# A change to a kernel

A Trainium2 kernel in Tile. Each change is traced through the code before it is run; then its result is given, and at the end why.

## The inputs

From the reference program:

~~~python
D_MODEL = 1024
BATCH = 1
SEQ = 256
DEPTH = 2
PLE_DIM = 256
BLOCK_Q = 128
DIFF_HEADS = 4
DIFF_DK = 64
DIFF_DV = 2 * DIFF_DK
RET_HEADS = 4
RET_DK = 64
RET_DV = 128
RET_CHUNK = 128
FOX_HEADS = 16
FOX_DH = D_MODEL // FOX_HEADS
REL_BUCKETS = 32
REL_MAX_DIST = 128
N_GROUPS = 4
EXPERTS_PER_GROUP = 4
N_EXPERTS = N_GROUPS * EXPERTS_PER_GROUP
TOP_K = 2
D_FF_EXPERT = D_MODEL // 2
DEEPNORM_ALPHA = (2 * DEPTH) ** 0.25
DEEPNORM_BETA = (8 * DEPTH) ** -0.25
LN_EPS = 1e-5
ROPE_BASE = 10000.0
A_QK = DIFF_HEADS * 2 * DIFF_DK
A_V = DIFF_HEADS * DIFF_DV
B_QK = RET_HEADS * RET_DK
B_V = RET_HEADS * RET_DV
EVEN_IN = 2 * A_QK + A_V + 2 * B_QK + 2 * B_V
EVEN_OUT = A_V + B_V
ODD_IN = 3 * FOX_HEADS * FOX_DH + FOX_HEADS
kernel_name = "hybrid_diffattn_retnet_fox_groupmoe"
~~~

The reference program's inputs, by name, type and shape:

~~~text
x: float32 [1, 256, 1024]
p: float32 [2, 1, 256, 256]
rel_bias: float32 [32, 4]
router_w: float32 [1024, 16]
even_w_in: float32 [1, 1024, 3072]
even_w_out: float32 [1, 1024, 1024]
even_lambda: float32 [1, 4, 64]
even_diff_norm: float32 [1, 128]
even_ret_norm: float32 [1, 128]
odd_w_in: float32 [1, 1024, 3088]
odd_b_forget: float32 [1, 16]
odd_w_out: float32 [1, 1024, 1024]
ln_mix_g: float32 [2, 1024]
ln_mix_b: float32 [2, 1024]
ln_ffn_g: float32 [2, 1024]
ln_ffn_b: float32 [2, 1024]
moe_w_gate: float32 [2, 16, 1024, 512]
moe_w_up: float32 [2, 16, 1024, 512]
moe_w_down: float32 [2, 16, 512, 1024]
ple_proj: float32 [2, 256, 1024]
ple_gate: float32 [2, 1024, 1024]
~~~

## The kernel

This version passes the check below. Parts that the changes do not touch are left out, as marked.

~~~python
import math
from contextlib import ExitStack
import numpy as np
import concourse.bass as bass
import concourse.tile as tile
from concourse import mybir
from concourse._compat import with_exitstack
F32 = mybir.dt.float32
FR = mybir.dt.float32r
BF = mybir.dt.bfloat16
I32 = mybir.dt.int32
U32 = mybir.dt.uint32
AF = mybir.ActivationFunctionType
OP = mybir.AluOpType
AX = mybir.AxisListType
D = 1024
S = 256
FF = 512
NE = 16
CAP = 64
ALPHA = 4.0 ** 0.25
EPS = 1e-5
LAM_INIT = 0.8 - 0.6 * math.exp(-0.3 * 0)
NEG = -1e30
DEPTH = 2
def moe_steps(l):
    out = []
    for p in range(8):
        out.append([(n, l, e, kh) for n in ("g", "u") for kh in range(2) for e in (2 * p, 2 * p + 1)])
        if p:
            out.append([("d", l, e, fh) for fh in range(2) for e in (2 * p - 2, 2 * p - 1)])
        if p == 6:
            out.append([("pp", l)])
    out.append([("d", l, e, fh) for fh in range(2) for e in (14, 15)])
    return [c for s in out for c in s]
# ... lines 36 to 42 left out
            def qk(g):
                return [("oqk", g, kh) for kh in range(2)]
            def v(h):
                return [("ov", h, kh) for kh in range(2)]
# ... lines 47 to 51 left out
PLAN = plan()
AT = {k: i for i, k in enumerate(PLAN)}
NCHUNK = len(PLAN)
def piece(inp, key):
    n = key[0]
    def kn(w, k0, c0, nk=4, nc=512):
        return w[k0 * 128:(k0 + nk) * 128, c0:c0 + nc].reshape(nk, 128, nc).transpose(1, 0, 2)
# ... lines 59 to 78 left out
def t5_buckets():
    d = np.maximum(np.arange(256), 1).astype(np.float32)
    large = 16 + (np.log(d / np.float32(16)) / np.float32(math.log(8)) * np.float32(16)).astype(np.int32)
    large = np.minimum(large, 31)
    dist = np.arange(256)
    return np.where(dist < 16, dist, large)
C_ID, C_TRI, C_ONE, C_STR, C_SL, C_I16, C_W4, C_AI, C_CT, C_ST, C_J, C_END = (
    0, 128, 256, 384, 512, 576, 592, 596, 724, 852, 980, 1108)
# ... lines 87 to 117 left out
P_MG, P_MB, P_FG, P_FB, P_DG, P_RG, P_RW, P_WF, P_END = 0, 16, 32, 48, 64, 65, 66, 194, 322
def params(inp):
    p = np.zeros((128, P_END), np.float32)
    def col(a):
        return a.reshape(2, 8, 128).transpose(2, 0, 1).reshape(128, 16)
# ... lines 123 to 132 left out
def trunk(ctx: ExitStack, tc, w, xT_d, pT_d, prm_d, rows_d, rb_d, cst_d, e_d, dt_d, out):
    nc = tc.nc
    PE, ACT, DVE, POOL = nc.tensor, nc.scalar, nc.vector, nc.gpsimd
    const = ctx.enter_context(tc.tile_pool(name="const", bufs=1))
    big = ctx.enter_context(tc.tile_pool(name="big", bufs=1))
    wp = ctx.enter_context(tc.tile_pool(name="wp", bufs=NBUF))
    wsp = ctx.enter_context(tc.tile_pool(name="wsp", bufs=NSPL))
    small = ctx.enter_context(tc.tile_pool(name="small", bufs=2))
    psum = ctx.enter_context(tc.tile_pool(name="psum", bufs=4, space=bass.MemoryType.PSUM))
    dram = ctx.enter_context(tc.tile_pool(name="dram", bufs=1, space=bass.MemoryType.DRAM))
    def bank(tag, dt=F32):
        return psum.tile([128, 512], dt, name=tag, tag=tag)
    ahead = {}
    pos = [0]
    def fetch(n=1):
        for _ in range(n):
            i = pos[0]
            if i >= NCHUNK:
                return
            t = wp.tile([128, 2048], F32, name="wt", tag="wt")
            nc.sync.dma_start(out=t, in_=w[i])
            ahead[PLAN[i]] = t
            pos[0] += 1
    def take(*key, n=512):
        while key not in ahead:
            fetch()
        return ahead.pop(key).rearrange("p (k n) -> p k n", n=n)
    cst = const.tile([128, C_END], F32, name="cst")
    prm = const.tile([128, P_END], F32, name="prm")
    def slot(i, name, dt=F32, shape=(128, 8, S)):
        return big.tile(list(shape), dt, name=name, tag=f"s{i}")
    x0 = slot(4, "x0")
    for k in range(4):
        nc.sync.dma_start(out=x0[:, 2 * k:2 * k + 2, :], in_=xT_d[:, 2 * k:2 * k + 2, :])
        if k == 0:
            fetch(1)
    nc.scalar.dma_start(out=cst, in_=cst_d)
    nc.scalar.dma_start(out=prm, in_=prm_d)
    ident = cst[:, C_ID:C_ID + 128]
    trione = cst[:, C_TRI:C_TRI + 256]
    ones = cst[:, C_ONE:C_ONE + 128]
    strict = cst[:, C_STR:C_STR + 128]
    slots = cst[:, C_SL:C_SL + 64]
    i16 = cst[:, C_I16:C_I16 + 16]
    w4 = cst[:, C_W4:C_W4 + 4]
    aident = cst[:, C_AI:C_AI + 128]
    rw = prm[:, P_RW:P_RW + 128].rearrange("p (k e) -> p k e", k=8)
    wf = prm[:, P_WF:P_WF + 128].rearrange("p (k e) -> p k e", k=8)
    identr = const.tile([128, 128], FR, name="identr")
    POOL.tensor_copy(identr, ident)
    mhalf = const.tile([128, 8], F32, name="mhalf")
    POOL.memset(mhalf, -0.5)
    def rsqrt(out_, in_):
        POOL.tensor_tensor(out_, in_, mhalf[:, 0:in_.shape[-1]], op=OP.pow)
    def split(hi, lo, src):
        ACT.activation(hi, src, AF.Copy)
        DVE.tensor_tensor(lo, src, hi, op=OP.subtract)
    def wsplit(wt, j, n=512):
        src = wt.rearrange("p k n -> p (k n)")[:, j * 1024:(j + 1) * 1024]
        hi = wsp.tile([128, 1024], FR, name="whi", tag="whi")
        lo = wsp.tile([128, 1024], FR, name="wlo", tag="wlo")
        split(hi, lo, src)
        return [t.rearrange("p (k n) -> p k n", n=n) for t in (hi, lo)]
    def mm3(o, wa, wb, start, stop):
        for i, (p, q) in enumerate(((0, 0), (1, 0), (0, 1))):
            PE.matmul(o, lhsT=wa[p], rhs=wb[q], start=start and i == 0, stop=stop and i == 2, skip_group_check=True)
    def proj_T(banks, wts, x2, nblk):
        for u in range(4):
            w2 = wsplit(wts[u // 2], u % 2)
            for kk in range(2):
                k = 2 * u + kk
                for b in range(nblk):
                    o = banks[b // 2].rearrange("p (b t) -> p b t", b=2)[:, b % 2, :]
                    mm3(o, [t[:, kk, b * 128:(b + 1) * 128] for t in w2], [t[:, k, :] for t in x2],
                        k == 0 and b % 2 == 0, k == 7)
    def proj_tok(banks, wts, x2):
        for u in range(4):
            w2 = wsplit(wts[u // 2], u % 2)
            for kk in range(2):
                k = 2 * u + kk
                for tt in range(2):
                    mm3(banks[tt], [t[:, k, tt * 128:(tt + 1) * 128] for t in x2], [t[:, kk, :] for t in w2],
                        k == 0, k == 7)
    def norm_stats(banks2, name):
        st = small.tile([128, 2, 6], F32, name=name + "st")
        for i in range(2):
            DVE.bn_stats(st[:, i, :], banks2[i])
        mv = small.tile([128, 2], F32, name=name + "mv")
        DVE.bn_aggr(mv, st)
        ve = small.tile([128, 1], F32, name=name + "ve")
        DVE.tensor_scalar(ve, mv[:, 1:2], EPS / ALPHA ** 2, None, op0=OP.add)
        rs = small.tile([128, 1], F32, name=name + "rs")
        rsqrt(rs, ve)
        return mv[:, 0:1], rs
    def layer_norm_T(acc, dst, g0, b0, tok, parts=None):
        for tt in range(2):
            mu, rs = norm_stats(acc[tt], "ln")
            for nh in range(2):
                DVE.tensor_scalar(tok[:, tt, nh * 512:(nh + 1) * 512], acc[tt][nh], mu, rs,
                                  op0=OP.subtract, op1=OP.mult)
        for kb in range(4):
            pt = bank("w").rearrange("p (b t) -> p b t", b=2)
            for b in range(2):
                for tt in range(2):
                    k = 2 * kb + b
                    PE.transpose(pt[:, b, tt * 128:(tt + 1) * 128], tok[:, tt, k * 128:(k + 1) * 128], ident)
            for b in range(2):
                k = 2 * kb + b
                ACT.activation(dst[:, k, :], pt[:, b, :], AF.Identity, bias=prm[:, b0 + k:b0 + k + 1],
                               scale=prm[:, g0 + k:g0 + k + 1])
                if parts:
                    DVE.tensor_copy(parts[0][:, k, :], dst[:, k, :])
                    DVE.tensor_tensor(parts[1][:, k, :], dst[:, k, :], parts[0][:, k, :], op=OP.subtract)
    def even(x2, y2, acc):
        with ExitStack() as es:
            one = es.enter_context(tc.tile_pool(name="ev1", bufs=1))
            two = es.enter_context(tc.tile_pool(name="ev2", bufs=2))
# ... lines 250 to 253 left out
            rb = one.tile([33, 4], F32, name="rb")
# ... lines 255 to 257 left out
            dt = one.tile([128, 4, 256], F32, name="dt")
            nc.scalar.dma_start(out=dt.rearrange("p h t -> p (h t)"), in_=dt_d)
            lsum = one.tile([128, 2], F32, name="lsum")
            lscr = one.tile([128, 64], F32, name="lscr")
# ... lines 262 to 265 left out
            lexp = one.tile([128, 2], F32, name="lexp")
            ACT.activation(lexp, lsum, AF.Exp)
            nlam = one.tile([128, 1], F32, name="nlam")
# ... lines 269 to 272 left out
            for dst, c0 in ((qaT, 0), (kaT, 512)):
# ... lines 274 to 279 left out
                if c0 == 0:
# ... lines 281 to 284 left out
                    scr = dram.tile([4, 384], F32, name="scr")
# ... lines 286 to 290 left out
            bias = one.tile([128, 4, 384], F32, name="bias")
            for i in range(2):
                o = bank("w")
                PE.matmul(o, lhsT=cst[:, C_J:C_J + 128], rhs=brev[:, 2 * i:2 * i + 2, :].rearrange("p h k -> p (h k)"),
                          start=True, stop=True)
                o = o.rearrange("p (h k) -> p h k", h=2)
                DVE.tensor_copy(bias[:, 2 * i:2 * i + 2, 0:256], o)
                DVE.tensor_copy(bias[:, 2 * i:2 * i + 2, 256:384], o[:, :, 128:256])
            apT = {}
            def a_scores(h):
                t = two.tile([128, 2, 384], F32, name="t")
                for c in range(2):
                    s = bank("w")
                    r = slice(c * 64, c * 64 + 64)
                    PE.matmul(s[:, 0:256], lhsT=qaT[r, h, 128:256], rhs=kaT[r, h, :], start=True, stop=True)
                    PE.matmul(s[:, 256:384], lhsT=qaT[r, h, 0:128], rhs=kaT[r, h, 0:128], start=True, stop=True)
                    DVE.tensor_tensor(t[:, c, :], s[:, 0:384], bias[:, h, :], op=OP.add)
                nm = two.tile([128, 2, 2], F32, name="nm")
                DVE.tensor_reduce(nm[:, 1, :], t[:, :, 0:256], axis=AX.X, op=OP.max, negate=True)
                DVE.tensor_reduce(nm[:, 0, :], t[:, :, 256:384], axis=AX.X, op=OP.max, negate=True)
                rs = two.tile([128, 2, 2], F32, name="rs")
                for tt, c0, c1 in ((1, 0, 256), (0, 256, 384)):
                    for c in range(2):
                        ACT.activation(t[:, c, c0:c1], t[:, c, c0:c1], AF.Exp, bias=nm[:, tt, c:c + 1],
                                       accum_out=rs[:, tt, c:c + 1])
                ri = two.tile([128, 2, 2], F32, name="ri", bufs=4)
                DVE.reciprocal(ri, rs)
                co = two.tile([128, 2], F32, name="co")
                DVE.scalar_tensor_tensor(co, rs[:, :, 0], nlam, ri[:, :, 1], op0=OP.mult, op1=OP.mult)
                ap = two.tile([128, 384], F32, name="ap")
                for tt, c0, c1 in ((1, 0, 256), (0, 256, 384)):
                    DVE.scalar_tensor_tensor(ap[:, c0:c1], t[:, 1, c0:c1], co[:, tt:tt + 1], t[:, 0, c0:c1],
                                             op0=OP.mult, op1=OP.add)
                pt = bank("w")
                PE.transpose(pt[:, 0:128], ap[:, 256:384], ident)
                PE.transpose(pt[:, 128:256], ap[:, 0:128], ident)
                PE.transpose(pt[:, 256:384], ap[:, 128:256], ident)
                aT = two.tile([128, 384], F32, name="aT", bufs=4)
                ACT.activation(aT, pt[:, 0:384], AF.Copy)
                apT[h] = (aT, ri)
            def tok(c0):
                wts = [take("ein", c0, kh) for kh in range(2)]
                bk = [bank("acc") for _ in range(2)]
                proj_tok(bk, wts, x2)
                return bk
            a_scores(0)
            qk = tok(1536)
            a_scores(1)
            rot = slot(3, "rot", shape=(128, 4, 512))
            for tt in range(2):
                q3 = qk[tt].rearrange("p (h d) -> p h d", d=64)
                ctb = cst[:, C_CT + 64 * tt:C_CT + 64 * tt + 64]
                stb = cst[:, C_ST + 64 * tt:C_ST + 64 * tt + 64]
                DVE.tensor_tensor(rot[:, tt, :].rearrange("p (h d) -> p h d", d=64), q3,
                                  ctb[:, None, :].to_broadcast([128, 8, 64]), op=OP.mult)
                sw = rot[:, 2 + tt, :].rearrange("p (h d) -> p h d", d=64)
                for i in range(2):
                    DVE.tensor_tensor(sw[:, :, 32 * i:32 * i + 32], q3[:, :, 32 - 32 * i:64 - 32 * i],
                                      stb[:, None, 32 * i:32 * i + 32].to_broadcast([128, 8, 32]), op=OP.mult)
                DVE.tensor_tensor(rot[:, tt, :], rot[:, tt, :], sw.rearrange("p h d -> p (h d)"), op=OP.add)
            va = tok(1024)
            va_sb = one.tile([128, 2, 512], F32, name="va_sb")
            for tt in range(2):
                ACT.activation(va_sb[:, tt, :], va[tt], AF.Copy)
            a_scores(2)
            qkT = one.tile([128, 4, 256], F32, name="qkT")
            for i in range(2):
                pt = bank("w").rearrange("p (b t) -> p b t", b=2)
                for b in range(2):
                    for tt in range(2):
                        c = (2 * i + b) * 128
                        PE.transpose(pt[:, b, tt * 128:(tt + 1) * 128], rot[:, tt, c:c + 128], ident)
                ACT.activation(qkT[:, 2 * i:2 * i + 2, :], pt, AF.Copy)
            vb = tok(2048)
            vb_sb = one.tile([128, 2, 512], F32, name="vb_sb")
            for tt in range(2):
                ACT.activation(vb_sb[:, tt, :], vb[tt], AF.Copy)
            a_scores(3)
            sT = one.tile([128, 4, 384], F32, name="sT")
            for h in range(4):
                r = slice((h % 2) * 64, (h % 2) * 64 + 64)
                s = bank("w")
                PE.matmul(s[:, 0:256], lhsT=qkT[r, 2 + h // 2, 0:128], rhs=qkT[r, h // 2, :], start=True, stop=True)
                PE.matmul(s[:, 256:384], lhsT=qkT[r, 2 + h // 2, 128:256], rhs=qkT[r, h // 2, 128:256],
                          start=True, stop=True)
                DVE.tensor_tensor(sT[:, h, 0:256], s[:, 0:256], dt[:, h, :], op=OP.mult)
                DVE.tensor_tensor(sT[:, h, 256:384], s[:, 256:384], dt[:, h, 0:128], op=OP.mult)
            gb = tok(2560)
            sg = one.tile([128, 2, 512], F32, name="sg")
            for tt in range(2):
                ACT.activation(sg[:, tt, :], gb[tt], AF.Silu)
            def pv(src, v, tt, h, o):
                q = slice(h * 128, (h + 1) * 128)
                PE.matmul(o[:, q], lhsT=src[:, tt * 128:(tt + 1) * 128], rhs=v[:, 0, q], start=True, stop=tt == 0)
                if tt:
                    PE.matmul(o[:, q], lhsT=src[:, 256:384], rhs=v[:, 1, q], start=False, stop=True)
            yh, yl = slot(2, "yh", FR), slot(3, "yl", FR)
            y2.extend((yh, yl))
            gs = one.tile([128, 2], F32, name="gs")
            DVE.tensor_scalar(gs[:, 0:1], prm[:, P_DG:P_DG + 1], (1.0 - LAM_INIT) / ALPHA, None, op0=OP.mult)
            DVE.tensor_scalar(gs[:, 1:2], prm[:, P_RG:P_RG + 1], 1.0 / ALPHA, None, op0=OP.mult)
            def to_yT(src, k0, g, tt):
                pt = bank("w").rearrange("p (b t) -> p b t", b=4)
                for h in range(4):
                    PE.transpose(pt[:, h, :], src[:, h * 128:(h + 1) * 128], ident)
                c = slice(tt * 128, (tt + 1) * 128)
                ACT.activation(yh[:, k0:k0 + 4, c], pt, AF.Copy, scale=g)
                DVE.scalar_tensor_tensor(yl[:, k0:k0 + 4, c], pt, g, yh[:, k0:k0 + 4, c],
                                         op0=OP.mult, op1=OP.subtract)
            for tt in range(2):
# ... lines 401 to 403 left out
                ms = two.tile([128, 4], F32, name="ms")
                sq = two.tile([128, 128], F32, name="sq")
                for h in range(4):
                    ACT.activation(sq, o[:, h * 128:(h + 1) * 128], AF.Square, accum_out=ms[:, h:h + 1])
                ra = two.tile([128, 4], F32, name="ra")
                for h in range(4):
                    DVE.tensor_copy(ra[:, h:h + 1], apT[h][1][:, tt, 0:1])
                v = two.tile([128, 4], F32, name="v")
# ... lines 412 to 414 left out
                sc = two.tile([128, 4], F32, name="sc")
                rsqrt(sc, v)
                DVE.tensor_tensor(sc, sc, ra, op=OP.mult)
                y = two.tile([128, 512], F32, name="ya")
# ... lines 419 to 421 left out
            for tt in range(2):
# ... lines 423 to 425 left out
                st = two.tile([128, 4, 6], F32, name="bst")
                mv = two.tile([128, 4, 2], F32, name="bmv")
# ... lines 428 to 430 left out
                v = two.tile([128, 4], F32, name="bv")
                DVE.tensor_scalar(v, mv[:, :, 1], EPS, None, op0=OP.add)
                sc = two.tile([128, 4], F32, name="bsc")
                rsqrt(sc, v)
                y = two.tile([128, 512], F32, name="ya")
# ... lines 436 to 441 left out
            out_proj(0, x2, y2, acc)
    def out_proj(l, x2, y2, acc):
        for tt in range(2):
            acc.append([bank("acc") for _ in range(2)])
        for tt in range(2):
            for k in range(8):
                for i in range(2):
                    PE.matmul(acc[tt][k // 4][:, (k % 4) * 128:(k % 4 + 1) * 128],
                              lhsT=x2[i][:, k, tt * 128:(tt + 1) * 128], rhs=identr,
                              start=k % 4 == 0 and i == 0, stop=False, skip_group_check=True)
        for kh in range(2):
            for nh in range(2):
                wt = take("wo", l, kh, nh)
                for u in range(2):
                    w2 = wsplit(wt, u)
                    for tt in range(2):
                        for kk in range(2):
                            k = 4 * kh + 2 * u + kk
                            mm3(acc[tt][nh], [t[:, k, tt * 128:(tt + 1) * 128] for t in y2],
                                [t[:, kk, :] for t in w2], False, k == 7)
    def odd(x2, y2, acc):
        with ExitStack() as es:
            one = es.enter_context(tc.tile_pool(name="od1", bufs=1))
            two = es.enter_context(tc.tile_pool(name="od2", bufs=2))
            bf_row = one.tile([128, 16], F32, name="bf_row")
            nc.scalar.dma_start(out=bf_row, in_=bass.AP(tensor=rows_d.tensor, offset=rows_d.offset + 256,
                                                        ap=[[0, 128], [1, 16]]))
            identb = one.tile([128, 128], BF, name="identb")
            POOL.tensor_copy(identb, ident)
            negm = one.tile([128, 128], BF, name="negm")
            POOL.tensor_scalar(negm, strict, NEG, None, op0=OP.mult)
            sel = one.tile([96, 16, 128], BF, name="sel")
            POOL.tensor_copy(sel[0:64], cst[0:64, C_ID:C_ID + 16][:, :, None].to_broadcast([64, 16, 128]))
            for i in (1, 2):
                POOL.tensor_copy(sel[32 * i:32 * i + 32], cst[32 * i:32 * i + 32, C_ID + 32 * i:C_ID + 32 * i + 16]
                                 [:, :, None].to_broadcast([32, 16, 128]))
            zf = bank("w").rearrange("p (t e) -> p t e", t=2)
            for tt in range(2):
                for k in range(8):
                    for i in range(2):
                        PE.matmul(zf[:, tt, 0:16], lhsT=x2[i][:, k, tt * 128:(tt + 1) * 128].bitcast(F32),
                                  rhs=wf[:, k, :], start=k == 0 and i == 0, stop=k == 7 and i == 1)
            z = one.tile([128, 2, 16], F32, name="z")
            DVE.tensor_tensor(z, zf[:, :, 0:16], bf_row[:, None, :].to_broadcast([128, 2, 16]), op=OP.add)
            az = one.tile([128, 2, 16], F32, name="az")
            ACT.activation(az, z, AF.Abs)
            ACT.activation(az, az, AF.Exp, scale=-1.0)
            ACT.activation(az, az, AF.Ln, bias=1.0)
            lf = one.tile([128, 2, 96], F32, name="lf")
            POOL.memset(lf, 0.0)
            for i in range(3):
                DVE.scalar_tensor_tensor(lf[:, :, 32 * i:32 * i + 16], z, 0.0, az, op0=OP.min, op1=OP.subtract)
            pc = bank("w")
            PE.matmul(pc[0:96, 0:256], lhsT=lf[:, 0, :], rhs=trione, start=True, stop=False, skip_group_check=True)
            PE.matmul(pc[0:96, 128:256], lhsT=lf[:, 1, :], rhs=trione[:, 0:128], start=False, stop=True,
                      skip_group_check=True)
            cum3 = one.tile([96, 256], BF, name="cum3")
            res = one.tile([96, 256], F32, name="res")
            part = one.tile([96, 256], BF, name="part")
            ACT.activation(res, pc[0:96, 0:256], AF.Copy, scale=-1.0)
            DVE.tensor_copy(cum3, res)
            for i in (1, 2):
                DVE.tensor_copy(part, res)
# ... lines 505 to 510 left out
            def values(vh):
                wts = [take("ov", vh, kh) for kh in range(2)]
                bk = [bank("acc") for _ in range(2)]
                proj_tok(bk, wts, x2)
                v_sb[vh] = vv[:, 2 * vh:2 * vh + 2, :]
                for tt in range(2):
                    ACT.activation(v_sb[vh][:, tt, :], bk[tt], AF.Copy)
            def qk_proj(g):
                wts = [take("oqk", g, kh) for kh in range(2)]
                bk = [bank("acc") for _ in range(2)]
                proj_T(bk, wts, x2, 4)
                q = two.tile([128, 2, 256], F32, name="qT")
                k = two.tile([128, 2, 256], F32, name="kT")
                ACT.activation(q.rearrange("p b t -> p (b t)"), bk[0], AF.Copy, scale=0.125)
                ACT.activation(k.rearrange("p b t -> p (b t)"), bk[1], AF.Copy)
                return q, k
            def scores(g, b, q, k):
                sb = [bank("w") for _ in range(2)]
                for i in range(2):
                    r = slice(64 * i, 64 * i + 64)
                    PE.matmul(sb[i][:, 0:256], lhsT=q[r, b, 128:256], rhs=k[r, b, :], start=True, stop=False,
                              skip_group_check=True)
                    PE.matmul(sb[i][:, 256:384], lhsT=q[r, b, 0:128], rhs=k[r, b, 0:128], start=False, stop=False,
                              skip_group_check=True)
                ps = []
                for i in range(2):
                    h = 4 * g + 2 * b + i
                    s = sb[i]
                    PE.matmul(s[:, 0:256], lhsT=sel[:, h, :], rhs=cum3, start=False, stop=False, skip_group_check=True)
                    PE.matmul(s[:, 256:384], lhsT=sel[:, h, :], rhs=cum3[:, 0:128], start=False, stop=False,
                              skip_group_check=True)
                    PE.matmul(s[:, 128:256], lhsT=identb, rhs=negm, start=False, stop=True, skip_group_check=True)
                    PE.matmul(s[:, 256:384], lhsT=identb, rhs=negm, start=False, stop=True, skip_group_check=True)
                    nm = two.tile([128, 2], F32, name="nm", bufs=4)
                    DVE.tensor_reduce(nm[:, 1:2], s[:, 0:256], axis=AX.X, op=OP.max, negate=True)
                    DVE.tensor_reduce(nm[:, 0:1], s[:, 256:384], axis=AX.X, op=OP.max, negate=True)
                    p = two.tile([128, 384], F32, name="p", bufs=4)
                    rs = two.tile([128, 2], F32, name="rs", bufs=4)
                    for tt, c0, c1 in ((1, 0, 256), (0, 256, 384)):
                        ACT.activation(p[:, c0:c1], s[:, c0:c1], AF.Exp, bias=nm[:, tt:tt + 1],
                                       accum_out=rs[:, tt:tt + 1])
                    ri = two.tile([128, 2], F32, name="ri", bufs=4)
# ... lines 553 to 557 left out
                for i in range(2):
                    pt = bank("w")
                    p = ps[i]
                    PE.transpose(pt[:, 0:128], p[:, 256:384], ident)
                    PE.transpose(pt[:, 128:256], p[:, 0:128], ident)
                    PE.transpose(pt[:, 256:384], p[:, 128:256], ident)
                    t = two.tile([128, 384], F32, name="pT", bufs=4)
                    if i:
# ... lines 566 to 597 left out
    def router(l, hT, keep):
        lg = bank("w").rearrange("p (t e) -> p t e", t=2)
        for tt in range(2):
# ... lines 601 to 603 left out
        T = small.tile
        def new(shape, name, dt=F32):
            return T([128] + shape, dt, name=name)
        nm = new([2], "r_nm")
# ... lines 608 to 610 left out
        for tt in range(2):
# ... lines 612 to 624 left out
        DVE.tensor_tensor(t2, t2, t3, op=OP.max)
# ... lines 626 to 628 left out
        DVE.tensor_reduce(gm, gs, axis=AX.X, op=OP.max)
        DVE.tensor_tensor(gs, gs, gm[:, :, None].to_broadcast([128, 2, 4]), op=OP.is_equal)
        DVE.tensor_tensor(gs, gs, w4[:, None, :].to_broadcast([128, 2, 4]), op=OP.mult)
        DVE.tensor_reduce(gm, gs, axis=AX.X, op=OP.max)
        DVE.tensor_tensor(gs, gs, gm[:, :, None].to_broadcast([128, 2, 4]), op=OP.is_equal)
        out1 = new([2, 4], "r_o1")
        DVE.tensor_scalar(out1, gs, 1.0, None, op0=OP.subtract)
# ... lines 636 to 639 left out
        DVE.tensor_tensor(pm, p3, ing, op=OP.mult)
        DVE.tensor_tensor(pm, pm, o1b, op=OP.add)
        pm2 = pm.rearrange("p (t g) a -> p t (g a)", t=2)
        m8, x8 = new([2, 8], "r_m8"), new([2, 8], "r_x8", U32)
        for tt in range(2):
# ... lines 645 to 649 left out
        for tt in range(2):
            DVE.tensor_tensor(eq[:, tt], i16[:, None, :].to_broadcast([128, 2, 16]),
                              xf[:, tt, :, None].to_broadcast([128, 2, 16]), op=OP.is_equal)
        M = new([2, 16], "r_M")
        DVE.tensor_tensor(M, eq[:, :, 0, :], eq[:, :, 1, :], op=OP.add)
        pp = bank("w")
        pv = pp[:, 0:32].rearrange("p (t e) -> p t e", t=2)
        PE.matmul(pv[:, 0, :], lhsT=strict, rhs=M[:, 0, :], start=True, stop=True)
        PE.matmul(pv[:, 1, :], lhsT=ones, rhs=M[:, 0, :], start=True, stop=False)
        PE.matmul(pv[:, 1, :], lhsT=strict, rhs=M[:, 1, :], start=False, stop=True)
        PE.matmul(pp[0:1, 32:48], lhsT=ones[:, 0:1], rhs=M[:, 0, :], start=True, stop=False)
        PE.matmul(pp[0:1, 32:48], lhsT=ones[:, 0:1], rhs=M[:, 1, :], start=False, stop=True)
        pos = keep.tile([128, 2, 16], F32, name="r_pos")
        DVE.scalar_tensor_tensor(pos, pv, 1.0, M, op0=OP.add, op1=OP.mult)
        gsum = new([2], "r_gsum")
        DVE.tensor_tensor(gsum, m8[:, :, 0], m8[:, :, 1], op=OP.add)
        DVE.reciprocal(gsum, gsum)
        gv = new([2, 2], "r_gv")
        DVE.tensor_tensor(gv, m8[:, :, 0:2], gsum[:, :, None].to_broadcast([128, 2, 2]), op=OP.mult)
        DVE.tensor_tensor(eq.rearrange("p t j e -> p (t j) e"), eq.rearrange("p t j e -> p (t j) e"),
                          gv.rearrange("p t j -> p (t j)")[:, :, None].to_broadcast([128, 4, 16]), op=OP.mult)
        gate = keep.tile([128, 2, 16], F32, name="r_gate")
        DVE.tensor_tensor(gate, eq[:, :, 0, :], eq[:, :, 1, :], op=OP.add)
        fm = small.tile([1, 1], F32, name="r_fm")
        DVE.tensor_reduce(fm, pp[0:1, 32:48], axis=AX.X, op=OP.max)
        fi = keep.tile([1, 1], I32, name="r_fi")
        DVE.tensor_scalar(fi, fm, float(CAP), None, op0=OP.is_gt)
        return pos, gate, fi
    def moe(l, hT, n2, acc, keep, two):
            nh_, nl_ = n2
            pos, gate, fi = router(l, hT, keep)
            g0, b0 = P_MG + 8 * l, P_MB + 8 * l
            xg, aT, sT, gsl = {}, {}, {}, {}
            def gather(q):
                sel = two.tile([128, 2, 4 * CAP], FR, name="sel")
                for tt in range(2):
                    e = slice(4 * q, 4 * q + 4)
                    DVE.tensor_tensor(sel[:, tt].rearrange("p (e s) -> p e s", e=4),
                                      slots[:, None, :].to_broadcast([128, 4, CAP]),
                                      pos[:, tt, e, None].to_broadcast([128, 4, CAP]), op=OP.is_equal)
                xt = two.tile([128, 8, 256], F32, name="xg")
                for kb in range(4):
                    o = bank("w").rearrange("p (b s) -> p b s", b=2)
                    for b in range(2):
                        k = 2 * kb + b
                        for tt in range(2):
                            for i in range(2):
                                PE.matmul(o[:, b, :], lhsT=n2[i][:, tt, k * 128:(k + 1) * 128], rhs=sel[:, tt, :],
                                          start=tt == 0 and i == 0, stop=tt == 1 and i == 1, skip_group_check=True)
                    for b in range(2):
                        k = 2 * kb + b
                        ACT.activation(xt[:, k, :], o[:, b, :], AF.Identity, bias=prm[:, b0 + k:b0 + k + 1],
                                       scale=prm[:, g0 + k:g0 + k + 1])
                xg[q] = xt
                o = bank("w").rearrange("p (b t) -> p b t", b=2)
                og = bank("w")
                s32 = sel.bitcast(F32)
                for b in range(2):
                    for tt in range(2):
                        c = slice(b * 128, (b + 1) * 128)
                        PE.transpose(o[:, b, tt * 128:(tt + 1) * 128], s32[:, tt, c], ident)
                        PE.matmul(og[:, 16 * b:16 * b + 16], lhsT=s32[:, tt, c], rhs=gate[:, tt, :],
                                  start=tt == 0, stop=tt == 1, skip_group_check=True)
                st = two.tile([128, 2, 256], FR, name="sT")
                DVE.tensor_copy(st, o)
                sT[q] = st
                gg = two.tile([128, 2], F32, name="gg")
                for i in range(2):
# ... lines 718 to 720 left out
            def gate_up(p):
                ps = {}
                for n in ("g", "u"):
# ... lines 724 to 728 left out
                    for k in range(8):
                        for i in range(2):
                            c = (p % 2) * 128 + 64 * i
                            PE.matmul(o[64 * i:64 * i + 64, :], lhsT=xg[p // 2][:, k, c:c + 64],
                                      rhs=ws[i, k // 4][:, k % 4, :], start=k == 0, stop=k == 7)
                a = two.tile([128, FF], F32, name="a")
# ... lines 735 to 737 left out
                for f in range(4):
                    PE.transpose(pt[:, f * 128:(f + 1) * 128], a[:, f * 128:(f + 1) * 128], ident)
                t = two.tile([128, 4, 128], F32, name="aT")
                DVE.tensor_copy(t.rearrange("p f s -> p (f s)"), pt)
                aT[p] = t
            def down(p):
                ws = {}
                for fh in range(2):
                    for i in range(2):
                        ws[i, fh] = take("d", l, 2 * p + i, fh, n=1024)
                ob = [bank("w") for _ in range(2)]
                for f in range(4):
                    for nh in range(2):
                        for i in range(2):
                            PE.matmul(ob[nh][64 * i:64 * i + 64, :], lhsT=aT[p][:, f, 64 * i:64 * i + 64],
                                      rhs=ws[i, f // 2][:, f % 2, nh * 512:(nh + 1) * 512],
                                      start=f == 0, stop=f == 3)
                y2 = [two.tile([128, D], FR, name=n) for n in ("eyh", "eyl")]
                gg = gsl[p // 2][:, p % 2:p % 2 + 1]
                for nh in range(2):
                    c = slice(nh * 512, (nh + 1) * 512)
                    ACT.activation(y2[0][:, c], ob[nh], AF.Copy, scale=gg)
                    DVE.scalar_tensor_tensor(y2[1][:, c], ob[nh], gg, y2[0][:, c], op0=OP.mult, op1=OP.subtract)
                for tt in range(2):
                    for nh in range(2):
                        for i in range(2):
                            PE.matmul(acc[tt][nh], lhsT=sT[p // 2][:, p % 2, tt * 128:(tt + 1) * 128],
                                      rhs=y2[i][:, nh * 512:(nh + 1) * 512], start=p == 0 and i == 0,
                                      stop=p == 7 and i == 1, skip_group_check=True)
            def residual():
                for tt in range(2):
                    for k in range(8):
                        PE.matmul(acc[tt][k // 4][:, (k % 4) * 128:(k % 4 + 1) * 128],
                                  lhsT=hT[:, k, tt * 128:(tt + 1) * 128], rhs=ident, start=False, stop=False,
                                  skip_group_check=True)
            def overflow():
                T = two.tile
# ... lines 775 to 777 left out
                for e in range(NE):
                    a = {}
                    for tt in range(2):
                        o = {}
                        for n in ("g", "u"):
                            o[n] = bank("w")
                            for k in range(8):
                                wt = T([128, 512], F32, name="ow", tag="eyh")
                                nc.sync.dma_start(out=wt, in_=w[AT[n, l, e, k // 4], :,
                                                               (k % 4) * 512:(k % 4 + 1) * 512])
                                PE.matmul(o[n], lhsT=hT[:, k, tt * 128:(tt + 1) * 128], rhs=wt,
                                          start=k == 0, stop=k == 7)
                        at = T([128, FF], F32, name="oa", tag="a")
                        ACT.activation(at, o["g"], AF.Silu)
                        DVE.scalar_tensor_tensor(at, at, og[:, tt, e:e + 1], o["u"], op0=OP.mult, op1=OP.mult)
                        pt = bank("w")
                        for f in range(4):
                            PE.transpose(pt[:, f * 128:(f + 1) * 128], at[:, f * 128:(f + 1) * 128], ident)
                        a[tt] = T([128, 4, 128], F32, name="oaT", tag="eyl")
                        ACT.activation(a[tt].rearrange("p f s -> p (f s)"), pt, AF.Copy)
                    for f in range(4):
                        for nh in range(2):
                            wt = T([128, 512], F32, name="ow", tag="eyh")
                            c = (f % 2) * 1024 + nh * 512
                            nc.sync.dma_start(out=wt, in_=w[AT["d", l, e, f // 2], :, c:c + 512])
                            for tt in range(2):
                                PE.matmul(acc[tt][nh], lhsT=a[tt][:, f, :], rhs=wt, start=False, stop=False,
                                          skip_group_check=True)
            def pp():
                pT = two.tile([128, 2, S], F32, name="pT", tag="pT", bufs=1)
                nc.scalar.dma_start(out=pT, in_=pT_d[l])
                wpp = take("pp", l, n=1024)
                ppT = keep.tile([128, 8, S], F32, name="ppT")
                for kb in range(4):
                    pb = bank("w").rearrange("p (b t) -> p b t", b=2)
                    for b in range(2):
                        for k in range(2):
                            c = (2 * kb + b) * 128
                            PE.matmul(pb[:, b, :], lhsT=wpp[:, k, c:c + 128], rhs=pT[:, k, :],
                                      start=k == 0, stop=k == 1, skip_group_check=True)
                    DVE.tensor_copy(ppT[:, 2 * kb:2 * kb + 2, :], pb)
                return ppT
            for tt in range(2):
                acc.append([bank("acc") for _ in range(2)])
            gather(0)
            for p in range(8):
# ... lines 824 to 835 left out
                if p == PPAT:
                    ppT = pp()
            down(7)
            return ppT
    def ple(l, h2T, h22, ppT, two):
        xh, xl = (slot(3, "xh", FR), slot(0, "xl", FR)) if l < DEPTH - 1 else (None, None)
        for nh in range(2):
            wts = [take("pg", l, nh, kh) for kh in range(2)]
            gb = [bank("acc") for _ in range(2)]
            proj_T(gb, wts, h22, 4)
            for i in range(2):
                k0 = 4 * nh + 2 * i
                th = two.tile([128, 2, S], F32, name="th", tag="a")
                ACT.activation(th, gb[i].rearrange("p (b t) -> p b t", b=2), AF.Tanh, scale=0.5)
                DVE.scalar_tensor_tensor(th, th, 1.0, ppT[:, k0:k0 + 2, :], op0=OP.add, op1=OP.mult)
                xn = two.tile([128, 2, S], F32, name="xn", tag="aT")
                DVE.scalar_tensor_tensor(xn, th, 0.5, h2T[:, k0:k0 + 2, :], op0=OP.mult, op1=OP.add)
                if xh is not None:
                    split(xh[:, k0:k0 + 2, :], xl[:, k0:k0 + 2, :], xn)
                    continue
                for tt in range(2):
                    po = bank("w")
                    for b in range(2):
                        PE.transpose(po[:, b * 128:(b + 1) * 128], xn[:, b, tt * 128:(tt + 1) * 128], ident)
                    ob = two.tile([128, 256], F32, name="ob", tag="eyh")
                    ACT.activation(ob, po[:, 0:256], AF.Copy)
                    nc.sync.dma_start(out=out[tt * 128:(tt + 1) * 128, k0 * 128:(k0 + 2) * 128], in_=ob)
        return xh, xl
    x2 = slot(0, "xh", FR), slot(1, "xl", FR)
    for k in range(4):
        split(x2[0][:, 2 * k:2 * k + 2, :], x2[1][:, 2 * k:2 * k + 2, :], x0[:, 2 * k:2 * k + 2, :])
    for l in range(DEPTH):
        acc, y2 = [], []
        (even if l == 0 else odd)(x2, y2, acc)
        with ExitStack() as es:
            keep = es.enter_context(tc.tile_pool(name=f"mk{l}", bufs=1))
            two = es.enter_context(tc.tile_pool(name=f"mo{l}", bufs=2))
            sx = (0, 1) if l == 0 else (3, 0)
            n = slot(sx[0], "n", shape=(128, 2, D))
            hT = slot(sx[1], "hT")
            layer_norm_T(acc, hT, P_MG + 8 * l, P_MB + 8 * l, n)
            n2 = slot(4, "nh", FR, (128, 2, D)), slot(2, "nl", FR, (128, 2, D))
            for tt in range(2):
                split(n2[0][:, tt, :], n2[1][:, tt, :], n[:, tt, :])
            acc = []
            ppT = moe(l, hT, n2, acc, keep, two)
            n = slot(3, "n", shape=(128, 2, D))
            h2T = slot(4, "h2T")
            h22 = slot(2, "h2h", FR), slot(1, "h2l", FR)
            layer_norm_T(acc, h2T, P_FG + 8 * l, P_FB + 8 * l, n, h22)
            x2 = ple(l, h2T, h22, ppT, two)
NBUF = 10
NSPL = 2
PPAT = 6
def kernel(**inputs):
    import concourse.bacc as bacc
    from concourse.bass_utils import run_bass_kernel_spmd
    inp = {k: np.asarray(v) for k, v in inputs.items()}
    c, e, dt = consts()
    arrays = {
        "in_w_dram": np.stack([piece(inp, k) for k in PLAN]),
        "in_xT_dram": inp["x"][0].T.reshape(8, 128, S).transpose(1, 0, 2),
        "in_pT_dram": inp["p"][:, 0].transpose(0, 2, 1).reshape(DEPTH, 2, 128, S).transpose(0, 2, 1, 3),
        "in_prm_dram": params(inp),
        "in_rows_dram": np.concatenate([inp["even_lambda"][0].reshape(-1), inp["odd_b_forget"][0]]),
        "in_rb_dram": np.concatenate([inp["rel_bias"], np.ones((1, 4), np.float32)], 0),
        "in_cst_dram": c,
        "in_e_dram": e,
        "in_dt_dram": dt,
    }
    arrays = {k: np.ascontiguousarray(v) for k, v in arrays.items()}
    nc = bacc.Bacc("TRN2", target_bir_lowering=False, num_devices=1)
    args = [nc.dram_tensor(k, v.shape, mybir.dt.from_np(v.dtype), kind="ExternalInput").ap() for k, v in arrays.items()]
    args.append(nc.dram_tensor("out_0_dram", (S, D), F32, kind="ExternalOutput").ap())
    with tile.TileContext(nc) as tc:
        trunk(tc, *args)
    r = run_bass_kernel_spmd(nc, [arrays], core_ids=[0])
    return r.results[0]["out_0_dram"].reshape(1, S, D)
~~~

## The check

Each version is built for the chip and then run in the instruction-level simulator with its race detector on. The run must end, and the outputs must be finite and agree with the reference within bounds. A version can fail by a data race, a semaphore race, a deadlock, NaN or inf, wrong values, a read of memory that it has not written, or a refusal by the build. The simulator fills memory that was never written with NaN and refuses most reads of bytes that still belong to an earlier tile. Tile gives a tile its slot at its first write; tiles of one tag take their slots in the order in which the code first writes them, while other ready work may be reordered; a deadlock over slots is found when the kernel is built.

## Change 1, to the kernel above

~~~diff
--- before.py
+++ after.py
@@ -179,7 +179,7 @@
     rw = prm[:, P_RW:P_RW + 128].rearrange("p (k e) -> p k e", k=8)
     wf = prm[:, P_WF:P_WF + 128].rearrange("p (k e) -> p k e", k=8)
     identr = const.tile([128, 128], FR, name="identr")
-    POOL.tensor_copy(identr, ident)
+    DVE.tensor_copy(identr, ident)
     mhalf = const.tile([128, 8], F32, name="mhalf")
     POOL.memset(mhalf, -0.5)
     def rsqrt(out_, in_):
@@ -317,7 +317,7 @@
                 DVE.reciprocal(ri, rs)
                 co = two.tile([128, 2], F32, name="co")
                 DVE.scalar_tensor_tensor(co, rs[:, :, 0], nlam, ri[:, :, 1], op0=OP.mult, op1=OP.mult)
-                ap = two.tile([128, 384], F32, name="ap")
+                ap = t[:, 0, :]
                 for tt, c0, c1 in ((1, 0, 256), (0, 256, 384)):
                     DVE.scalar_tensor_tensor(ap[:, c0:c1], t[:, 1, c0:c1], co[:, tt:tt + 1], t[:, 0, c0:c1],
                                              op0=OP.mult, op1=OP.add)
@@ -361,12 +361,13 @@
                         c = (2 * i + b) * 128
                         PE.transpose(pt[:, b, tt * 128:(tt + 1) * 128], rot[:, tt, c:c + 128], ident)
                 ACT.activation(qkT[:, 2 * i:2 * i + 2, :], pt, AF.Copy)
+            a_scores(3)
             vb = tok(2048)
-            vb_sb = one.tile([128, 2, 512], F32, name="vb_sb")
+            vg = slot(4, "vg", shape=(128, 4, 512))
+            vb_sb, sg = vg[:, 0:2, :], vg[:, 2:4, :]
             for tt in range(2):
                 ACT.activation(vb_sb[:, tt, :], vb[tt], AF.Copy)
-            a_scores(3)
-            sT = one.tile([128, 4, 384], F32, name="sT")
+            sT = one.tile([128, 4, 384], F32, name="sT", tag="bias")
             for h in range(4):
                 r = slice((h % 2) * 64, (h % 2) * 64 + 64)
                 s = bank("w")
@@ -376,7 +377,6 @@
                 DVE.tensor_tensor(sT[:, h, 0:256], s[:, 0:256], dt[:, h, :], op=OP.mult)
                 DVE.tensor_tensor(sT[:, h, 256:384], s[:, 256:384], dt[:, h, 0:128], op=OP.mult)
             gb = tok(2560)
-            sg = one.tile([128, 2, 512], F32, name="sg")
             for tt in range(2):
                 ACT.activation(sg[:, tt, :], gb[tt], AF.Silu)
             def pv(src, v, tt, h, o):
@@ -467,14 +467,12 @@
             nc.scalar.dma_start(out=bf_row, in_=bass.AP(tensor=rows_d.tensor, offset=rows_d.offset + 256,
                                                         ap=[[0, 128], [1, 16]]))
             identb = one.tile([128, 128], BF, name="identb")
-            POOL.tensor_copy(identb, ident)
+            DVE.tensor_copy(identb, ident)
             negm = one.tile([128, 128], BF, name="negm")
-            POOL.tensor_scalar(negm, strict, NEG, None, op0=OP.mult)
-            sel = one.tile([96, 16, 128], BF, name="sel")
-            POOL.tensor_copy(sel[0:64], cst[0:64, C_ID:C_ID + 16][:, :, None].to_broadcast([64, 16, 128]))
-            for i in (1, 2):
-                POOL.tensor_copy(sel[32 * i:32 * i + 32], cst[32 * i:32 * i + 32, C_ID + 32 * i:C_ID + 32 * i + 16]
-                                 [:, :, None].to_broadcast([32, 16, 128]))
+            DVE.tensor_scalar(negm, strict, NEG, None, op0=OP.mult)
+            sel = one.tile([96, 16], BF, name="sel")
+            DVE.tensor_tensor(sel, cst[0:96, C_ID:C_ID + 16], cst[0:96, C_ID + 32:C_ID + 48], op=OP.add)
+            DVE.tensor_tensor(sel, sel, cst[0:96, C_ID + 64:C_ID + 80], op=OP.add)
             zf = bank("w").rearrange("p (t e) -> p t e", t=2)
             for tt in range(2):
                 for k in range(8):
@@ -536,8 +534,8 @@
                 for i in range(2):
                     h = 4 * g + 2 * b + i
                     s = sb[i]
-                    PE.matmul(s[:, 0:256], lhsT=sel[:, h, :], rhs=cum3, start=False, stop=False, skip_group_check=True)
-                    PE.matmul(s[:, 256:384], lhsT=sel[:, h, :], rhs=cum3[:, 0:128], start=False, stop=False,
+                    PE.matmul(s[:, 0:256], lhsT=sel[:, h:h + 1].to_broadcast([96, 128]), rhs=cum3, start=False, stop=False, skip_group_check=True)
+                    PE.matmul(s[:, 256:384], lhsT=sel[:, h:h + 1].to_broadcast([96, 128]), rhs=cum3[:, 0:128], start=False, stop=False,
                               skip_group_check=True)
                     PE.matmul(s[:, 128:256], lhsT=identb, rhs=negm, start=False, stop=True, skip_group_check=True)
                     PE.matmul(s[:, 256:384], lhsT=identb, rhs=negm, start=False, stop=True, skip_group_check=True)
@@ -675,7 +673,7 @@
         fi = keep.tile([1, 1], I32, name="r_fi")
         DVE.tensor_scalar(fi, fm, float(CAP), None, op0=OP.is_gt)
         return pos, gate, fi
-    def moe(l, hT, n2, acc, keep, two):
+    def moe(l, hT, n2, acc, keep, two, free):
             nh_, nl_ = n2
             pos, gate, fi = router(l, hT, keep)
             g0, b0 = P_MG + 8 * l, P_MB + 8 * l
@@ -687,7 +685,7 @@
                     DVE.tensor_tensor(sel[:, tt].rearrange("p (e s) -> p e s", e=4),
                                       slots[:, None, :].to_broadcast([128, 4, CAP]),
                                       pos[:, tt, e, None].to_broadcast([128, 4, CAP]), op=OP.is_equal)
-                xt = two.tile([128, 8, 256], F32, name="xg")
+                xt = slot(free[q % 2], "xg")
                 for kb in range(4):
                     o = bank("w").rearrange("p (b s) -> p b s", b=2)
                     for b in range(2):
@@ -752,7 +750,7 @@
                             PE.matmul(ob[nh][64 * i:64 * i + 64, :], lhsT=aT[p][:, f, 64 * i:64 * i + 64],
                                       rhs=ws[i, f // 2][:, f % 2, nh * 512:(nh + 1) * 512],
                                       start=f == 0, stop=f == 3)
-                y2 = [two.tile([128, D], FR, name=n) for n in ("eyh", "eyl")]
+                y2 = [wsp.tile([128, D], FR, name=n, tag=n) for n in ("whi", "wlo")]
                 gg = gsl[p // 2][:, p % 2:p % 2 + 1]
                 for nh in range(2):
                     c = slice(nh * 512, (nh + 1) * 512)
@@ -782,7 +780,7 @@
                         for n in ("g", "u"):
                             o[n] = bank("w")
                             for k in range(8):
-                                wt = T([128, 512], F32, name="ow", tag="eyh")
+                                wt = wsp.tile([128, 512], F32, name="ow", tag="whi")
                                 nc.sync.dma_start(out=wt, in_=w[AT[n, l, e, k // 4], :,
                                                                (k % 4) * 512:(k % 4 + 1) * 512])
                                 PE.matmul(o[n], lhsT=hT[:, k, tt * 128:(tt + 1) * 128], rhs=wt,
@@ -793,11 +791,11 @@
                         pt = bank("w")
                         for f in range(4):
                             PE.transpose(pt[:, f * 128:(f + 1) * 128], at[:, f * 128:(f + 1) * 128], ident)
-                        a[tt] = T([128, 4, 128], F32, name="oaT", tag="eyl")
+                        a[tt] = T([128, 4, 128], F32, name="oaT", tag="aT")
                         ACT.activation(a[tt].rearrange("p f s -> p (f s)"), pt, AF.Copy)
                     for f in range(4):
                         for nh in range(2):
-                            wt = T([128, 512], F32, name="ow", tag="eyh")
+                            wt = wsp.tile([128, 512], F32, name="ow", tag="whi")
                             c = (f % 2) * 1024 + nh * 512
                             nc.sync.dma_start(out=wt, in_=w[AT["d", l, e, f // 2], :, c:c + 512])
                             for tt in range(2):
@@ -857,7 +855,7 @@
                     po = bank("w")
                     for b in range(2):
                         PE.transpose(po[:, b * 128:(b + 1) * 128], xn[:, b, tt * 128:(tt + 1) * 128], ident)
-                    ob = two.tile([128, 256], F32, name="ob", tag="eyh")
+                    ob = two.tile([128, 256], F32, name="ob", tag="a")
                     ACT.activation(ob, po[:, 0:256], AF.Copy)
                     nc.sync.dma_start(out=out[tt * 128:(tt + 1) * 128, k0 * 128:(k0 + 2) * 128], in_=ob)
         return xh, xl
@@ -878,13 +876,13 @@
             for tt in range(2):
                 split(n2[0][:, tt, :], n2[1][:, tt, :], n[:, tt, :])
             acc = []
-            ppT = moe(l, hT, n2, acc, keep, two)
+            ppT = moe(l, hT, n2, acc, keep, two, (sx[0], 3 - 2 * l))
             n = slot(3, "n", shape=(128, 2, D))
             h2T = slot(4, "h2T")
             h22 = slot(2, "h2h", FR), slot(1, "h2l", FR)
             layer_norm_T(acc, h2T, P_FG + 8 * l, P_FB + 8 * l, n, h22)
             x2 = ple(l, h2T, h22, ppT, two)
-NBUF = 10
+NBUF = 14
 NSPL = 2
 PPAT = 6
 def kernel(**inputs):
@@ -904,7 +902,7 @@
         "in_dt_dram": dt,
     }
     arrays = {k: np.ascontiguousarray(v) for k, v in arrays.items()}
-    nc = bacc.Bacc("TRN2", target_bir_lowering=False, num_devices=1)
+    nc = bacc.Bacc("TRN2", target_bir_lowering=False, num_devices=1, dynamic_dma_scratch_size=1024)
     args = [nc.dram_tensor(k, v.shape, mybir.dt.from_np(v.dtype), kind="ExternalInput").ap() for k, v in arrays.items()]
     args.append(nc.dram_tensor("out_0_dram", (S, D), F32, kind="ExternalOutput").ap())
     with tile.TileContext(nc) as tc:
~~~

### Trace

**Step 1. The hunks in order.**
- `identr` copy: POOL to DVE.
- `ap` becomes `t[:, 0, :]` (in place, pool ev2).
- `a_scores(3)` moves above `tok(2048)`. `vb_sb` and `sg` become halves of `vg` in tag `s4`. `sT` takes tag `bias`.
- `identb` and `negm` go to DVE. `sel` shrinks to [96,16], built by two DVE adds, and the two `lhsT` operands in `scores` become broadcasts.
- `xg` moves from `two` to tags `s{free[q % 2]}`.
- `eyh`/`eyl` in `down` become `wsp` tags `whi`/`wlo`.
- `overflow`: `ow` to `wsp` tag `whi`; `oaT` from tag `eyl` to tag `aT`.
- `ob` in `ple`: tag `a`.
- NBUF 10 to 14; DMA scratch 1024.

**Step 2. In-place `ap`.** The op writes `ap[:, c0:c1]` and reads `t[:, 0, c0:c1]` and `t[:, 1, c0:c1]`. Does it overwrite unread elements? Output and in1 are the same elements in the same order, and `t[:, 1]` is disjoint. The tt=1 trip covers columns 0:256 and tt=0 covers 256:384. The three transposes then read `t`, so its slot is released after them. Correct values.

**Step 3. `sT` in tag `bias`.** Both tiles are [128,4,384] with one slot. The last reader of `bias` is `DVE.tensor_tensor(t[:, c, :], s[:, 0:384], bias[:, h, :]...)` for h=3, which now stands before the first `sT` write. No cycle arises.

**Step 4. `vg` in `s4`.** The printed earlier tenant is `x0`, read only by the initial splits. The size, 4·512·4 = 8192 B, equals the slot's. `vb_sb` is written from `vb`, `sg` by Silu, each before its use. The next printed tenant, `nh`, comes after `even`. If an omitted line of `even` also uses `s4`, the printed lines do not show it.

**Step 5. `sel`.** Column h of the three identity slices is 1 at partitions h, 32+h and 64+h. Their sum for h=0 is 1 at 0, 32, 64; for h=15 at 15, 47, 79; rows 16–31 are 0. The old build gave the same rows, each repeated 128 times. Values 0 and 1 are exact in bf16. Both SBUF inputs of each add start at partition 0, so the cross-quadrant hang does not apply. The operand `sel[:, h:h+1].to_broadcast([96, 128])` has step 0, K=96 and 128 columns. The Trainium skill's TensorE page gives fast weight load a column-step range of -1,023 to 1,024, which includes 0. Its start, 2h bytes, is element aligned.

**Step 6. DVE copies.** `identr`, `identb` and `negm` are SBUF to SBUF, written whole before their matmuls. DVE may write all these dtypes.

**Step 7. `xg` slots.** For l=0, `free` is (0, 3). `s0` held `n`, finished after the splits; `s3` held `yl`, finished with `out_proj`. hT is in `s1`, n2 in `s4` and `s2`. q=0,1,2,3 take s0, s3, s0, s3, the rotation two buffers gave. Afterwards `n` takes `s3` once `xg[3]` is read, and `xl` takes `s0`. For l=1, `free` is (3, 1): n was in s3, hT is in s0, n2 in s4/s2, and s1 is free unless an omitted `odd` tile outlives `out_proj`. After moe, `h2l` takes s1. No overlap of live tiles is seen.

**Step 8. `down` through `wsp`.** `whi` and `wlo` are 4096 B each, and [128, D] FR is 4096 B. Each pair is written and consumed inside one `down`. `wsplit` tiles do not stay live across it. The slots rotate.

**Step 9. `ow` in `whi`.** It is 2048 B in a 4096 B slot, consumed by the next matmuls. At most one is needed at a time, so two slots suffice.

**Step 10. `oaT` in tag `aT`: how many slots are free?** The tag has 2 slots (`two`, bufs=2, no override). `gate_up(p)` writes `t = two.tile([128, 4, 128], F32, name="aT")`, and only `down(p)` reads it, at `lhsT=aT[p][:, f, ...]`. In `overflow`, `a[0]` and `a[1]` are both filled before `for f in range(4)` reads either, so it needs two slots together.

Where is `overflow` called? That line is left out, but printed lines bound it. Its matmuls into `acc` have `start=False`, and `down(0)` opens acc with `start=p == 0 and i == 0`, which would discard earlier contributions; so it follows `down(0)`. After the loop only `down(7)` and the return are printed, so the call precedes `down(7)`.

Does some point between them have no `aT` live? `down(7)` outside the loop means `down` lags by one. `moe_steps` emits the 8 g/u chunks of p before the 4 d chunks of p-1. Running `down(p-1)` first would hold the 8 unread g/u chunks while the d chunks come in, against the passing NBUF of 10. Hence `gate_up(p)` likely precedes `down(p-1)`. At p=1: aT[0], aT[1] live, then down(0) leaves aT[1]. At p=4, after down(3), aT[4] is live. At p=7, after down(6), aT[7] is live; before a `gate_up(p)`, aT[p-1] is live. At least one slot is always held.

**Step 11. Following it.** For e=0, tt=0, `a[0]` takes the one free slot. For tt=1, the first write of `a[1]` needs the slot of aT[p]. That slot is released by the `ob` matmuls of `down(p)`, which come later. Could they be scheduled first? Their `ob = [bank("w") ...]` tiles have tag `w`, and overflow's own `w` banks precede them in code; a tag's first writes keep code order. If the call sits inside a Tile conditional, as the flag `fi` suggests, outside work also cannot be interleaved into it. `a[1]` waits for `down(p)`, and `down(p)` for overflow. Previously tag `eyl` had only tiles consumed within one `down`, so both its slots came free. This cycle exists whatever the routing data, since the block is always built.

**Step 12. `ob` in tag `a`.** `th` is dead after `xn` is computed; `ob` is 1024 B in a 2048 B slot and is drained by its DMA. It rotates.

**Step 13. Space.** The wt ring adds 4·8192 = 32768 B. In `even`, ap 3072, vb_sb 4096, sg 4096 and sT 6144 leave, 17408 B, so the net is 15360 B. Scratch falls from the 16 KiB carveout to 1024 B, which frees 15360 B. `even` therefore fits as it did. The MoE pools lose 16 KiB of xg and 16 KiB of eyh/eyl. `odd` gains about 28.7 KB net, and its total cannot be formed because tiles are left out; its printed tiles are modest. The printed DMAs are on sync and scalar, which need no SWDGE ring.

**Step 14. Weighing.** The data paths of steps 2 to 9 should give correct values. The fault expected first is the slot cycle of step 11, met while the schedule is built and independent of timing. The remaining doubt is the unseen call site and a space refusal in `odd`. The forecast is a deadlock over tag `aT`.

Verdict before the run: it deadlocks (chance of passing: 14 in 100).

### Result

The version deadlocked.

~~~text
DeadlockException: Deadlock detected!
Tile oaT_1850 (needed by I-1788, BassTileConditionalBlock from kernel.py::832) is waiting for a slot of tag 'aT' of pool 'mo0' (bufs=2); only 1 of that tag's slots is held (by aT_1649), but this control-flow block can't start until as many are free as its body uses.
Tile wt_4309 (needed by I-4310, InstDMACopy from kernel.py::153) is waiting for a slot of tag 'wt' (without tag= or offset=, a tile's tag is its name) of pool 'wp' (bufs=14); all of that tag's slots are held by wt_1754, wt_1756, wt_1758, wt_1760, wt_1762, wt_1764, wt_1766, wt_1768, wt_1770, wt_1772, wt_4268, wt_4270, wt_4305, wt_4307.
If the tiles on a line above must be live at the same time, raise bufs= for their tag or give some of them another tag.
  line 908, in kernel: with tile.TileContext(nc) as tc:
~~~

## Why change 1 failed

Another version passed the same check. Against the failing version:

~~~diff
--- before.py
+++ after.py
@@ -791,7 +791,7 @@
                         pt = bank("w")
                         for f in range(4):
                             PE.transpose(pt[:, f * 128:(f + 1) * 128], at[:, f * 128:(f + 1) * 128], ident)
-                        a[tt] = T([128, 4, 128], F32, name="oaT", tag="aT")
+                        a[tt] = wsp.tile([128, 4, 128], F32, name="oaT", tag="wlo")
                         ACT.activation(a[tt].rearrange("p f s -> p (f s)"), pt, AF.Copy)
                     for f in range(4):
                         for nh in range(2):
@@ -882,7 +882,7 @@
             h22 = slot(2, "h2h", FR), slot(1, "h2l", FR)
             layer_norm_T(acc, h2T, P_FG + 8 * l, P_FB + 8 * l, n, h22)
             x2 = ple(l, h2T, h22, ppT, two)
-NBUF = 14
+NBUF = 15
 NSPL = 2
 PPAT = 6
 def kernel(**inputs):
~~~

The rule comes from the message: a control-flow block "can't start until as many are free as its body uses". In `overflow`, `a[tt] = T([128, 4, 128], F32, name="oaT", tag="aT")` runs for `tt` 0 and 1 before `for f in range(4)` reads either, so the body uses 2 slots of `aT`. That tag has bufs=2 in pool `mo0`, so both must be free.

The message shows one held by `aT_1649`. `gate_up` writes those tiles, and the printed `down(p)` reads them as `lhsT=aT[p][:, f, 64 * i:64 * i + 64]`, so the holder likely waits for a `down` ordered after the block. Two free of two is never reached.

In the passing kernel `oaT` used tag `eyl`, whose tiles each `down` both writes and consumes, so both slots came free. Here `eyl` was merged into `wlo`, but `oaT` went to `aT`.

The second report, `wt_4309` with all 14 `wt` slots held, is likely a consequence: weights fetched ahead cannot be consumed past the stuck block.

The repair's `a[tt] = wsp.tile([128, 4, 128], F32, name="oaT", tag="wlo")` cures the fault: 2048 B tiles in 4096 B slots with two buffers, and no `wlo` tile outlives its own step. `NBUF = 15` leaves `aT` untouched. Whether 14 would do with the first hunk is not run.

On a chip. The build stops while the instructions are being ordered, so no program exists and nothing reaches a chip.

The trace in hindsight. The forecast was right. Step 10 decided it: two `oaT` tiles live together, while an `aT` tile from `gate_up` is always waiting for its `down`. Step 11 is false in "`a[0]` takes the one free slot": the block never starts, so nothing inside it takes a slot, and it waits for 2 free with 1 held. Steps 10 and 11 inferred the call site and the conditional from left-out lines; the message confirms the block by `BassTileConditionalBlock`. Ordering `down` behind the block through tag `w` remains a guess, since no line of the message names `w`.

The passing version keeps the other hunks and even has `NBUF = 15`, so it settles the doubts on space in `odd`, the `sel` broadcast, `vg` in `s4`, and the `xg` slots.

To carry over. When a tile inside a conditional block is moved to another tag, count how many slots of that tag the tiles first written in the body use and check that as many are free at the block's start. A tile carried from one pipeline step to the next, as `aT` is, already keeps one of them.
